# A change to a kernel

A Trainium2 kernel in Tile. Each change is traced through the code before it is run; then its result is given, and at the end why.

## The inputs

From the reference program:

~~~python
D_MODEL = 1024
BATCH = 1
SEQ = 1024
DEPTH = 2
N_MIXERS = 2
N_ATTN_LAYERS = (DEPTH + 1) // 2
N_HGRN_LAYERS = DEPTH // 2
ATTN_HEAD_DIM = 64
ATTN_HEADS = D_MODEL // ATTN_HEAD_DIM
DILATED_PATTERNS = ((128, 1), (512, 4), (2048, 16))
N_GROUPS = len(DILATED_PATTERNS)
ROPE_THETA = 10000.0
HGRN_EXPAND = 128
HGRN_HEADS = D_MODEL // HGRN_EXPAND
HGRN_DK = HGRN_EXPAND
HGRN_DV = D_MODEL // HGRN_HEADS
HGRN_CHUNK = 64
D_FF = 4 * D_MODEL
LN_EPS = 1e-5
RMS_EPS = 1e-6
DEEPNORM_ALPHA = (2 * DEPTH) ** 0.25
DEEPNORM_BETA = (8 * DEPTH) ** -0.25
kernel_name = 'hybrid_dilated_attn_hgrn2_deepnorm'
F32 = jnp.float32
_drawn_inputs = setup_inputs
def setup_inputs(seed: int = 0) -> dict:
    key = jax.random.key(seed)
    ks = jax.random.split(key, 13)
    d_attn_in = N_GROUPS * 3 * ATTN_HEADS * ATTN_HEAD_DIM
    d_attn_out = ATTN_HEADS * ATTN_HEAD_DIM
    d_hgrn_in = 2 * HGRN_HEADS * HGRN_DK + HGRN_HEADS * HGRN_DV
    d_hgrn_out = HGRN_HEADS * HGRN_DV
    nrm = lambda k, shape, scale: jax.random.normal(k, shape, F32) * scale
    return {
        'x': nrm(ks[0], (BATCH, SEQ, D_MODEL), 1.0),
        'attn_w_in': nrm(ks[1], (N_ATTN_LAYERS, D_MODEL, d_attn_in), D_MODEL ** -0.5),
        'attn_w_out': nrm(ks[2], (N_ATTN_LAYERS, d_attn_out, D_MODEL), d_attn_out ** -0.5 * DEEPNORM_BETA),
        'hgrn_w_in': nrm(ks[3], (N_HGRN_LAYERS, D_MODEL, d_hgrn_in), D_MODEL ** -0.5),
        'hgrn_w_out': nrm(ks[4], (N_HGRN_LAYERS, d_hgrn_out, D_MODEL), d_hgrn_out ** -0.5 * DEEPNORM_BETA),
        'hgrn_norm_g': 1.0 + nrm(ks[5], (N_HGRN_LAYERS, d_hgrn_out), 0.02),
        'lb_logits': nrm(ks[6], (DEPTH, HGRN_HEADS * HGRN_DK), 0.1),
        'ln_mix_g': 1.0 + nrm(ks[7], (DEPTH, D_MODEL), 0.02),
        'ln_mix_b': nrm(ks[8], (DEPTH, D_MODEL), 0.02),
        'ln_ffn_g': 1.0 + nrm(ks[9], (DEPTH, D_MODEL), 0.02),
        'ln_ffn_b': nrm(ks[10], (DEPTH, D_MODEL), 0.02),
        'ffn_w_up': nrm(ks[11], (DEPTH, D_MODEL, D_FF), D_MODEL ** -0.5),
        'ffn_w_down': nrm(ks[12], (DEPTH, D_FF, D_MODEL), D_FF ** -0.5 * DEEPNORM_BETA),
    }
def setup_inputs(seed=0):
    import zlib
    import numpy as np
    out = dict(_drawn_inputs(seed))
    spreads = {}
    factors = {'hgrn_norm_g': 60.239, 'lb_logits': 8.0}
    for name, (base, spread) in spreads.items():
        noise = np.random.default_rng([zlib.crc32(name.encode()), seed]).standard_normal(out[name].shape)
        drawn = base * np.exp(spread * noise) if base else spread * noise
        out[name] = __import__('jax').numpy.asarray(drawn.astype(out[name].dtype))
    for name, factor in factors.items():
        out[name] = (out[name] * factor).astype(out[name].dtype)
    return out
~~~

## The kernel

This version passes the check below. Parts that the changes do not touch are left out, as marked.

~~~python
import math
from contextlib import ExitStack
import concourse.bass as bass
import concourse.tile as tile
from concourse import mybir
from concourse.masks import make_identity
from concourse._compat import with_exitstack
F32 = mybir.dt.float32
F32R = mybir.dt.float32r
U8 = mybir.dt.uint8
AF = mybir.ActivationFunctionType
ALU = mybir.AluOpType
AX = mybir.AxisListType
P = 128
D = 1024
S = 1024
NK = D // P
HD = 64
NPAIR = 8
DIL = (1, 4, 16)
GORD = (2, 1, 0)
NG = 3
FF = 4096
NFF = FF // P
ALPHA = 4 ** 0.25
LN_EPS = 1e-5
RMS_EPS = 1e-6
CH = 64
NCH = S // CH
NSLOT = 49
LOWZ = -43.0
NPRE = 2
PREA = 3
SPILL = (6, 5)
NKA = (6, 7)
EARLY = (2, 0)
FIRSTW = {0: ((0, 3), (1, 3)), 1: ((0, 4), (1, 4)), 2: ((0, 5), (2, 0), (1, 5), (3, 0), (4, 0), (2, 1), (5, 0)),
          3: ((3, 1), (4, 1), (0, 6), (5, 1), (1, 6)), 4: ((0, 7),), 5: ((1, 7), (0, 8), (0, 9), (1, 8)),
          6: ((1, 9), (0, 10), (0, 11))}
NWARM = 24
NSUM = (0, 1, 2, 3, 5)
FIRSTO = (30, 34)
NAHEAD = 8
NSTAY = 4
LATE = ({1: 5, 4: 6, 8: 4, 11: 7}, {1: 4, 4: 5, 8: 6, 11: 7})
LOADUP = 6
SPLITUP = 3
HOLD = 5
LOADDN = 8
SPLITDN = 2
FIRSTDN = 3
SPLIT3 = 4
SHIFT = 4
LOADW = 8
SPLITW = 5
UNIT0 = 3
KEEP = {9: 2, 11: 3, 13: 4, 15: 5, 18: 6}
RESIDENT = 2
MIX = ((20, 21, 21, 24, 25, 28, 28, 30, 30, 32, 32, 34, 34, 35),
       (30, 31, 33, 34, 35, 38, 38, 40, 40, 42, 42, 44, 44, 45))
STATS = ((12, 13, 15), (22, 23, 25))
ROPES = ((-5, -3, -3, -1, 1, 2), (5, 7, 7, 9, 11, 11))
ROPES0 = ((-5, -2, -1, 2), (-4, 0, 1, 4))
PLAIN = ((0, 1, 1), (0, 0, 1), (0, 2, 1), (0, 1, 0), (0, 0, 0), (0, 2, 0), (1, 1, 1), (1, 1, 0))
# ... lines 65 to 71 stand in the diff
OFFS = ((1, 3, 5, 7, 9, 11), (11, 13, 15, 17, 19, 22))
@with_exitstack
def trunk_kernel(
    ctx: ExitStack,
    tc: tile.TileContext,
    x: bass.AP,
    xT: bass.AP,
    w_attn: bass.AP,
    w_attn_out: bass.AP,
    w_hgrn: bass.AP,
    w_hgrn_out: bass.AP,
    hgrn_g: bass.AP,
    lb_logits: bass.AP,
    ln_mix_g: bass.AP,
    ln_mix_b: bass.AP,
    ln_ffn_g: bass.AP,
    ln_ffn_b: bass.AP,
    w_up: bass.AP,
    w_down: bass.AP,
    cos_t: bass.AP,
    sin_t: bass.AP,
    masks: bass.AP,
    cmask: bass.AP,
    smask: bass.AP,
    bsel: bass.AP,
    out: bass.AP,
):
    nc = tc.nc
    cp = ctx.enter_context(tc.tile_pool(name="cp", bufs=1))
    up = ctx.enter_context(tc.tile_pool(name="up", bufs=NSLOT))
    wp = ctx.enter_context(tc.tile_pool(name="wp", bufs=3))
    sp = ctx.enter_context(tc.tile_pool(name="sp", bufs=4))
    ps = ctx.enter_context(tc.tile_pool(name="ps", bufs=1, space=bass.MemoryType.PSUM))
    dp = ctx.enter_context(tc.tile_pool(name="dp", bufs=1, space=bass.MemoryType.DRAM))
    def U(name, dt=F32):
        return up.tile([P, 1024], dt, name=name, tag="u")
    def bank(tag, name):
        return ps.tile([P, 512], F32, name=name, tag=tag, bufs={"mm": 3, "s": 2, "pt": 2, "o": 1}[tag])
    def small(shape, name, bufs=4, dt=F32):
        return sp.tile(shape, dt, name=name, tag=name, bufs=bufs)
    act = nc.scalar.activation
    class in_order:
        def __init__(self, engines):
            self.engines = engines
        def __enter__(self):
            self.first = len(nc.cur_bb.bb.instructions)
        def __exit__(self, *_):
            before = {}
            for i in list(nc.cur_bb.bb.instructions)[self.first:]:
                if i.engine in self.engines:
                    if i.engine in before:
                        tc.add_manual_dep(i, before[i.engine], mybir.DependencyInfo(
                            mybir.DependencyClass.NoSync, mybir.DependencyReason.DATA), reason="in_order")
                    before[i.engine] = i.name
    def latest():
        return list(nc.cur_bb.bb.instructions)[-1]
    def behind(i, names):
        for name in names:
            tc.add_manual_dep(i, name, mybir.DependencyInfo(
                mybir.DependencyClass.NoSync, mybir.DependencyReason.DATA), reason="behind")
    ahead_of = {"rows": [], "begin": []}
    nc.scalar.preload_act_table_set("natural_log_exp_and_others")
    ident = cp.tile([P, P], F32, name="ident")
    make_identity(nc, ident)
    warm = bank("s", "warm")
    for n in range(NWARM):
        nc.tensor.transpose(warm[:, n % 4 * P:(n % 4 + 1) * P], ident, ident)
    eps_ln = cp.tile([P, 1], F32, name="eps_ln")
    nc.gpsimd.memset(eps_ln, LN_EPS)
    eps_rms = cp.tile([P, 1], F32, name="eps_rms")
    nc.gpsimd.memset(eps_rms, RMS_EPS)
    one = cp.tile([P, 1], F32, name="one")
    nc.gpsimd.memset(one, 1.0)
    def split(raw, hi, lo):
        act(hi, raw, AF.Copy)
        nc.vector.tensor_sub(lo, raw, hi.bitcast(F32))
    def w_load(ap, name, raw=None):
        if raw is None:
# ... lines 150 to 155 left out
    class XT:
        def __init__(self, name):
            self.hi = [U(name + "h", F32R) for _ in range(NK // 2)]
            self.lo = [U(name + "l", F32R) for _ in range(NK // 2)]
        def h(self, k, c=slice(0, 512)):
            return self.hi[k // 2][:, (k % 2) * 512 + c.start:(k % 2) * 512 + c.stop]
        def l(self, k, c=slice(0, 512)):
# ... lines 163 to 174 left out
    def rows(ps_t, a, w, t, dm, ks, start, stop):
        n = len(ks)
        for i, k in enumerate(ks):
            ah, al = a[k]
            wh, wl = w[k][:2]
            c = slice(dm * 512, dm * 512 + 512)
# ... lines 181 to 183 left out
    def bcast_rows(ap, name):
        t = U(name)
        nc.sync.dma_start(t, ap.rearrange("(o d) -> o d", o=1).broadcast_to([P, D]))
        return t
    def ln_math(z, gB, bB, store=None, sums=False):
        mv = small([P, 2], "lnmv")
        if sums:
            a = small([P, 4], "lnsum")
# ... lines 192 to 196 left out
            nc.vector.tensor_scalar(mv[:, 1:2], a[:, 2:3], a[:, 3:4], 1.0 / D, op0=ALU.add, op1=ALU.mult)
            nc.vector.scalar_tensor_tensor(z, z, a[:, 1:2], gB, op0=ALU.add, op1=ALU.mult)
        else:
            st = small([P, 2, 6], "lnst")
# ... lines 201 to 203 left out
            nc.vector.scalar_tensor_tensor(z, z, mv[:, 0:1], gB, op0=ALU.subtract, op1=ALU.mult)
        w = small([P, 4], "lnw")
# ... lines 206 to 208 left out
        nc.vector.tensor_scalar(w[:, 2:3], mv[:, 1:2], LN_EPS, r, op0=ALU.add, op1=ALU.mult)
        nc.vector.tensor_scalar(w[:, 2:3], w[:, 2:3], r, -0.5, op0=ALU.mult, op1=ALU.mult)
        nc.vector.tensor_scalar(w[:, 3:4], w[:, 2:3], 1.5, r, op0=ALU.add, op1=ALU.mult)
        if store is not None:
            for i in range(2):
                c = slice(i * 512, i * 512 + 512)
                nc.vector.scalar_tensor_tensor(z[:, c], z[:, c], w[:, 3:4], bB[:, c], op0=ALU.mult, op1=ALU.add)
                nc.sync.dma_start(store[:, c], z[:, c])
            return
        nc.vector.scalar_tensor_tensor(z, z, w[:, 3:4], bB, op0=ALU.mult, op1=ALU.add)
# ... lines 219 to 234 left out
    def ln_tr(t, z, xs):
        x_ = xs[t // 4]
        c = slice((t % 4) * P, (t % 4) * P + P)
# ... lines 238 to 243 left out
    class Fast:
        def __init__(self, name):
            self.name, self.parts, self.raw, self.seen = name, {}, {}, []
        def tiles(self, n):
            if n not in self.parts:
                self.parts[n] = ([U(f"{self.name}{n}h", F32R) for _ in range(2)],
                                 [U(f"{self.name}{n}l", F32R) for _ in range(2)])
# ... lines 251 to 259 left out
        def add(self, t, z):
            half, c = t // 4, slice((t % 4) * P, (t % 4) * P + P)
# ... lines 262 to 286 left out
            if half == 1:
# ... lines 288 to 292 left out
                yield
# ... lines 294 to 296 left out
                yield
# ... lines 298 to 307 left out
            yield
# ... lines 309 to 314 left out
    def attention(pre, hc):
        out_of = []
        def evict(*args, **kw):
            act(*args, **kw)
# ... lines 319 to 329 left out
        L, R = slice(0, 512), slice(512, 1024)
        xtd = dp.tile([7, 2, P, 2048], F32, name="xtd")
        opT, xr, xc = {}, {}, {}
        def load_x(b, q, cs=(slice(0, 1024),)):
# ... lines 334 to 337 left out
        def combine_x(name, x, y, eng):
            xc[name] = [U("x" + name) for _ in range(2)]
            for q in range(2):
                eng.tensor_sub(xc[name][q], x[q], y[q])
        def combine_T(i):
# ... lines 343 to 345 left out
            elif i == 4:
# ... lines 347 to 361 left out
        def make_T(i, between=None):
# ... lines 363 to 365 left out
            hi = [U("xh", F32R) for _ in range(2)]
            lo = [U("xl", F32R) for _ in range(2)]
# ... lines 368 to 380 left out
        def get_T(m, n):
# ... lines 382 to 393 left out
            opT[m][n] = [U("xhl"[0] + "hl"[n], F32R) for _ in range(2)]
# ... lines 395 to 410 left out
        def split_w_(n):
# ... lines 412 to 421 left out
            elif i == 7:
                v.tensor_sub(a[2], a[0], a[2])
            elif i == 4:
# ... lines 425 to 438 left out
        mdram = dp.tile([NPAIR, NG, 2, 2, S], F32, name="mdram")
# ... lines 440 to 465 left out
        def pieces(pr, g, qT, kT, vT, og, sS, tail):
# ... lines 467 to 483 left out
            def qk(*tiles):
                sb = [bank("s", "s") for _ in range(2)]
                at, c0 = {}, 0
                for b in sum(tiles, ()):
                    prev = has_prev(b)
                    n = 192 if prev else 128
                    at[b] = slice(c0, c0 + n)
                    c0 += n
                    for a in range(2):
                        k0 = (b - 1) * P + a * 64 if prev else b * P
                        for h in range(2):
                            r = slice(h * HD, (h + 1) * HD)
                            nc.tensor.matmul(sb[h][a * 64:a * 64 + 64, at[b]],
                                             qT[r, b * P + a * 64:b * P + a * 64 + 64], kT[r, k0:k0 + n],
                                             start=True, stop=True, skip_group_check=True)
                for tile_ in tiles:
                    whole = wp.tile([P, 512], F32, name="p", tag="p")
                    st["p", tile_] = whole
                    for i, b in enumerate(tile_):
# ... lines 503 to 506 left out
                        for h in range(2):
                            nm = sS[:, 0, h, b:b + 1]
                            nc.vector.tensor_tensor_reduce(p[h], sb[h][:, at[b]], m, -0.125, 3.0e38,
                                                           op0=ALU.add, op1=ALU.min, accum_out=nm)
# ... lines 511 to 513 left out
            def qk16(j):
                sb = [bank("s", "s") for _ in range(2)]
                whole = wp.tile([P, 512], F32, name="p", tag="p")
                blocks = [(b, cl, slice((b % 4 * 2 + cl) * 64, (b % 4 * 2 + cl) * 64 + 64))
                          for b in range(4 * j, 4 * j + 4) for cl in range(2)]
                for b, cl, c in blocks:
                    q = slice(b * P + cl * 64, b * P + cl * 64 + 64)
                    for h in range(2):
                        r = slice(h * HD, (h + 1) * HD)
                        nc.tensor.matmul(sb[cl][(h ^ cl) * HD:(h ^ cl) * HD + HD, b % 4 * 64:b % 4 * 64 + 64],
                                         qT[r, q], kT[r, q], start=True, stop=True, skip_group_check=True)
                for b, cl, c in blocks:
                    nc.vector.tensor_tensor_reduce(whole[:, c], sb[cl][:, b % 4 * 64:b % 4 * 64 + 64],
                                                   mask[:, 320:384], -0.125, 3.0e38, op0=ALU.add, op1=ALU.min,
# ... lines 528 to 540 left out
            def pv16():
                o = [bank(tag, "o") for tag in ("o", "pt")]
                for b in range(8):
                    pts = st["pt", b // 4]
                    for cl in range(2):
                        r = slice(cl * 64, cl * 64 + 64)
# ... lines 547 to 564 left out
            def pv(*bs):
# ... lines 566 to 570 left out
                for b in bs:
                    pts = st.pop(("pt", b))
                    for a, h in ((a, h) for a in range(2) for h in range(2)):
                        f = slice(h * HD, (h + 1) * HD)
                        def v(shift, t, r=slice(0, P)):
# ... lines 576 to 601 left out
            def run(f, bs):
                return [lambda b=b: f(b) for b in bs]
            one = [(b,) for b in range(8)]
            if tail:
                return [
                    qks(*one[0:2]) + [vtrans, shift],
                    qks(*one[2:4]) + run(ptr, one[0:2]),
                    [lambda: pv(0, 1)] + qks(*one[4:6]) + run(ptr, one[2:4]),
                    [lambda: pv(2, 3)] + qks(*one[6:8]) + run(ptr, one[4:6]),
                    [lambda: pv(4, 5)] + run(ptr, one[6:8]),
# ... lines 612 to 614 left out
            if g == 2:
                return [run(qk16, (0,)) + [vtrans], run(qk16, (1,)) + run(ptr16, (0,)), run(ptr16, (1,)),
                        [pv16], [], []]
            if g == 1:
                return [qks((0, 2), (4, 6)) + [vtrans], [shift] + qks((1,), (3,)) + run(ptr, ((0, 2), (4, 6))),
                        qks((5,), (7,)) + run(ptr, ((1,), (3,))), first + run(ptr, ((5,), (7,))), [], second]
            return [qks(*one[0:2]) + [vtrans], [shift] + qks(*one[2:4]) + run(ptr, one[0:2]),
                    qks(*one[4:6]) + run(ptr, one[2:4]), first + qks(*one[6:8]) + run(ptr, one[4:6]),
                    run(ptr, one[6:8]), second]
        def combine_tr(pr, g, slot, ml, tail):
# ... lines 625 to 632 left out
            sr = small([P, P], "sr", 2)
            evict(sr[q0:q0 + 32], pt[q0:q0 + 32, 0:P], AF.Copy)
            yield
# ... lines 636 to 638 left out
            yield
# ... lines 640 to 648 left out
            yield
        def combine(pr, ml):
# ... lines 651 to 656 left out
            mn = small([16, P], "mn", 1)
# ... lines 658 to 662 left out
            yield
# ... lines 664 to 667 left out
            yield
# ... lines 669 to 674 left out
            yield
            v.tensor_sub(fl, l, fh.bitcast(F32))
            yield
# ... lines 678 to 684 left out
            yield
        def combine_mul(pr, og, hb):
            c = slice(hb * 512, hb * 512 + 512)
            acc = og[0]
            for g in GORD:
# ... lines 690 to 694 left out
                yield
            nc.vector.tensor_add(og[2][:, c], og[2][:, c], og[1][:, c])
            nc.vector.tensor_add(acc[:, c], acc[:, c], og[2][:, c])
            yield
# ... lines 699 to 704 left out
            yield
        oN = []
        fill = {}
        def at(slot, f):
            fill.setdefault(slot, []).append(f)
# ... lines 710 to 716 left out
        def product(n):
# ... lines 718 to 723 left out
            for k in range(4):
                wh, wl = w[:, k * P:(k + 1) * P], w[:, 512 + k * P:512 + (k + 1) * P]
                c = slice(k % 2 * 512, k % 2 * 512 + 512)
# ... lines 727 to 750 left out
            elif i == 1:
                v.tensor_add(c11, ox, p2)
            elif i == 6:
                evict(u2, ox, AF.Copy)
            elif i == 7:
                evict(u3, oy, AF.Copy)
            elif i == 4:
                evict(half_of(ey, 0, dy), oy, AF.Copy)
            elif i == 5:
# ... lines 760 to 764 left out
        def unit_work(gi, a, base):
            pr, g = groups[gi][a]
            if pr not in ml:
                ml[pr] = small([16, 2, NG, P], "ml", 1)
# ... lines 769 to 782 left out
            later = [lambda: [f() for f in work.pop(0)] for _ in range(5)]
            last = gi == len(groups) - 1
            trs = combine_tr(pr, g, slot, ml[pr], last)
            stats = [lambda: next(trs, None)] * 3
            mix = []
            if g == GORD[-1]:
                steps = combine(pr, ml[pr])
                mix = [lambda: next(steps, None)] * 5
                for hb in range(2):
                    muls = combine_mul(pr, ogs[pr], hb)
                    mix += [lambda muls=muls: next(muls, None)] * (4 + hb)
# ... lines 794 to 816 left out
        for n in range(len(seq)):
# ... lines 818 to 833 left out
            if n >= len(seq) - 2 * PREA - 1:
                next(early, None)
# ... lines 836 to 850 left out
            if n % 21 == 14:
                last = gi == len(groups) - 1
                base = n + 7
                work = [unit_work(gi, a, base) for a in range(2)]
                for a in range(2):
                    adds, rope_of, core, stats, mix = work[a]
                    steps = [f for t in range(2) for f in (lambda rope_of=rope_of, t=t: rope_of(t),
                                                           lambda adds=adds, t=t: adds[t][0](),
                                                           lambda adds=adds, t=t: adds[t][1]())]
                    if last:
                        both = [lambda f=f: (f[0](), f[1]()) for f in (steps[1:3], steps[4:6])]
                        tail.append(([steps[0], both[0], steps[3], both[1]], core, stats, mix))
                        continue
                    for k, f in zip(ROPES[a], steps):
                        at(base + k, f)
                    for k, f in enumerate(core):
                        at(base + UNIT0 + OFFS[a][k], f)
                    for k, f in zip(STATS[a], stats):
                        at(base + k, f)
                    for k, f in zip(MIX[a], mix):
                        at(base + k, f)
                if last:
                    for a in range(2):
                        for k, f in list(zip(ROPES0[a], tail[a][0])):
                            if k < -1:
                                at(base + k, f)
# ... lines 877 to 881 left out
        (ra, ca, sa, _), (rb, cb, sb_, mx) = tail
# ... lines 883 to 888 left out
    class Out:
# ... lines 890 to 896 left out
        def pre_steps(self, oN):
# ... lines 898 to 902 left out
            def steps():
                for k in range(PREA):
# ... lines 905 to 908 left out
                    yield
                    self.split_k(k, 0)
                    yield
            return steps()
        def split_w(self, k, dm):
            hi, lo, raw = self.w[k]
            c = slice(dm * 512, dm * 512 + 512)
# ... lines 916 to 921 left out
        def load(self, k, oN, h):
# ... lines 923 to 926 left out
            c = slice(h * 512, h * 512 + 512)
# ... lines 928 to 940 left out
    def outproj_ln(pr, oN, fill, resid, gB_ap, bB_ap, keep, weights):
# ... lines 942 to 946 left out
        for k in range(NK):
            a[k] = (lambda t, k=k: xo[t // 4].h(k, slice((t % 4) * P, (t % 4) * P + P)),
                    lambda t, k=k: xo[t // 4].l(k, slice((t % 4) * P, (t % 4) * P + P)))
# ... lines 950 to 976 left out
        def stage_a(tiles, ks):
            os = [bank("mm", "pmm") for _ in tiles]
            steps = [(k, i) for k in ks for i in range(len(tiles))]
            if len(tiles) == 3:
                steps[2:6] = [steps[n] for n in (3, 4, 2, 5)]
            for k, i in steps:
                rows(os[i], a, w, *tiles[i], (k,), k == ks[0], k == ks[-1])
                tick()
            for (t, dm), o in zip(tiles, os):
                c = slice(dm * 512, dm * 512 + 512)
                nc.vector.scalar_tensor_tensor(z[t][:, c], z[t][:, c], ALPHA, o, op0=ALU.mult, op1=ALU.add)
# ... lines 988 to 999 left out
        def second(n):
            for _ in range(n):
# ... lines 1002 to 1049 left out
        def tr(t):
            for _ in xn.add(t, z[t]):
                pass
        def fin(t, dms=(0, 1)):
            load_z(t)
            for dm in dms:
                c = slice(dm * 512, dm * 512 + 512)
# ... lines 1057 to 1063 left out
                if fresh:
                    nc.vector.scalar_tensor_tensor(z[t][:, c], z[t][:, c], ALPHA, o, op0=ALU.mult, op1=ALU.add)
# ... lines 1066 to 1107 left out
        for n, t in LATE[pr.mixer].items():
            steps = xn.add(t, z[t])
            for i in range(3):
                late[n + i] = lambda steps=steps: next(steps, None)
        return xn, late
    def ffn(li, res, gB_ap, bB_ap, last, pre=None):
        hd = hds[li]
        SRC = ("A11", "A12", "S4", "A22", "S1", "S2", "S3")
        NB = ("11", "21", "22", "T4", "T1", "T2", "T3")
        NP = NFF // 2
        v, g = nc.vector, nc.gpsimd
        L, R = slice(0, 512), slice(512, 1024)
# ... lines 1120 to 1123 left out
        st = [{} for _ in range(NP)]
        def key(p, half, i):
            return p, half, p < NAHEAD and i < 3
        def load_up(n):
# ... lines 1128 to 1130 left out
            if i == 6 and NSTAY <= p < NAHEAD:
                t = st[p]["a"] = U("upa")
                nc.sync.dma_start(t[:, L], p1d[li, p])
                nc.sync.dma_start(t[:, R], hd[0, p])
# ... lines 1135 to 1139 left out
        def split_up(n):
# ... lines 1141 to 1152 left out
            if i in (6, 7):
# ... lines 1154 to 1159 left out
                else:
                    v.tensor_sub(c1, a11, a21)
                    v.tensor_sub(c2, a12, comb[p][6])
                    comb[p].update({7: c1, 3: c2})
# ... lines 1164 to 1185 left out
        def store(p, n, ap):
            nc.sync.dma_start(hd[SRC.index(n), p], ap)
# ... lines 1188 to 1192 left out
        def product_up(n):
# ... lines 1194 to 1206 left out
            elif i == 2:
# ... lines 1208 to 1217 left out
            elif i == 7:
# ... lines 1219 to 1223 left out
            elif i == 5 and p >= NAHEAD:
# ... lines 1225 to 1227 left out
            elif i == 4:
                v.tensor_add(c21, o, pair_tile(p, "c")[0])
                square(p, "A12", c21)
            elif i == 3:
# ... lines 1232 to 1239 left out
        def sum_up(n):
            for f, o_, a_, b_, p, name in [sums.pop(0) for _ in range(min(n, len(sums)))]:
                f(o_, a_, b_)
                store(p, name, o_)
        ORD = (1, 6, 7, 5, 4, 2)
        PASS = ((0, 1), (2,), (3,))
        steps = [(i, j, (0, 1, 2, 3)) for i in ORD for j in range(NP)]
        steps += [(3, j, qs) for qs in PASS for j in range(NP)]
# ... lines 1248 to 1252 left out
        def load_down(n):
            if n >= len(steps):
                return
            i, j, qs = steps[n]
# ... lines 1257 to 1259 left out
            if i == 3:
                w = len(qs) * P
                js = 1024 // w
                if j % js == 0:
                    many[qs] = U("d3")
                    nc.sync.dma_start(many[qs].rearrange("p (j c) -> p j c", c=w),
                                      hd[i - 1, j:j + js, :, qs[0] * P:qs[0] * P + w].rearrange("j p c -> p j c"))
# ... lines 1267 to 1275 left out
            nc.sync.dma_start(t, hd[i - 1, j])
            if i == 1:
                nc.sync.dma_start(held(1, j), top[:, L])
            elif i == 6:
                nc.sync.dma_start(r, bot[:, R])
            elif i in (2, 4):
# ... lines 1282 to 1284 left out
        def split_down(n):
            if n >= len(steps):
# ... lines 1287 to 1295 left out
        def split_step(n):
            i, j, qs = steps[n]
# ... lines 1298 to 1311 left out
            elif i == 4:
                v.tensor_sub(r, r, held(2, j))
            elif i == 5:
                r = held(1, j)
            elif i == 7:
                r = held(3, j)
            elif i == 6:
# ... lines 1319 to 1326 left out
        cur = {}
        def product_down(n):
            i, j, qs = steps[n]
            sh, sl, T_ = ops[n]
            if j == 0 and i in (1, 5):
                cur["x"] = [bank(t, "pdx") for t in ("mm", "mm", "mm", "o")]
            if j == 0 and i in (6, 2):
                cur["y"] = [bank(t, "pdy") for t in ("s", "s", "pt", "pt")]
            o = cur["y" if i in (6, 7, 4, 2) else "x"]
# ... lines 1336 to 1352 left out
        def mix(t, c, other):
            v.scalar_tensor_tensor(z[t][:, c], z[t][:, c], ALPHA, other, op0=ALU.mult, op1=ALU.add)
# ... lines 1355 to 1371 left out
        def after(n):
            i, j, qs = steps[n]
            x_, y_ = cur.get("x"), cur.get("y")
# ... lines 1375 to 1381 left out
            if j == NP - 1:
# ... lines 1383 to 1385 left out
                elif i == 6:
                    for q in range(4):
                        v.tensor_add(piece("u2", q), y_[q], piece("p1", q))
                elif i == 7:
# ... lines 1390 to 1393 left out
                elif i == 5:
# ... lines 1395 to 1398 left out
                elif i == 4:
# ... lines 1400 to 1402 left out
                elif i == 2:
# ... lines 1404 to 1411 left out
                elif qs == PASS[0]:
# ... lines 1413 to 1419 left out
                elif qs == PASS[1]:
# ... lines 1421 to 1432 left out
            elif todo:
# ... lines 1434 to 1441 left out
        xf, late = yield
# ... lines 1443 to 1465 left out
        for n in range(len(steps)):
            if not last and steps[n] == (3, 0, PASS[0]):
# ... lines 1468 to 1471 left out
            if n + SPLIT3 < len(steps) and len(steps[n + SPLIT3][2]) == 1:
# ... lines 1473 to 1482 left out
    def hgrn_consts():
# ... lines 1484 to 1505 left out
        v.tensor_scalar(oml, lb, -1.0, 1.0, op0=ALU.mult, op1=ALU.add)
# ... lines 1507 to 1511 left out
        def cut(t, src, name):
# ... lines 1513 to 1515 left out
            v.tensor_scalar(m, m, -1.0, 1e30, op0=ALU.add, op1=ALU.mult)
# ... lines 1517 to 1519 left out
        v.tensor_scalar(dd, oml, -1.0, 1.0, op0=ALU.mult, op1=ALU.add)
# ... lines 1521 to 1531 left out
        v.tensor_scalar(g, g, -0.5 / P, None, op0=ALU.mult)
# ... lines 1533 to 1537 left out
    class GateW:
# ... lines 1539 to 1541 left out
        def ask(self):
            hd, t = self.order[0]
            self.raw = U("wr")
            nc.sync.dma_start(self.raw, w_hgrn[t * 8 + hd])
        def prefetch(self, i):
            if i < len(self.order) and i not in self.loaded:
                hd, t = self.order[i]
                self.loaded[i] = w_load(w_hgrn[t * 8 + hd], "w", self.raw if i == 0 else None)
    def hgrn(xs, late, consts, pre, gw):
# ... lines 1551 to 1554 left out
        sm = U("smask")
        nc.sync.dma_start(sm, smask)
        order, loaded, prefetch = gw.order, gw.loaded, gw.prefetch
        def head_pieces(hd, kd, kd2, qd, vT, dec, oNt):
# ... lines 1559 to 1563 left out
                        b = j * 4 + i
                        nc.tensor.transpose(pt[:, i * P:(i + 1) * P], src[:, b * P:(b + 1) * P], ident)
                    act(src[:, j * 512:(j + 1) * 512], pt, AF.Copy)
                st[name] = src
            def amat():
                s = bank("s", "as")
                for c in range(NCH):
                    x, cc = c % 2 * CH, slice(c * CH, (c + 1) * CH)
                    nc.tensor.matmul(s[x:x + CH, c // 2 * CH:c // 2 * CH + CH], kd[:, cc], qd[:, cc],
                                     start=True, stop=True, skip_group_check=True)
                for x in (slice(0, CH), slice(CH, P)):
                    nc.vector.copy_predicated(aTt[x].rearrange("p (t c) -> p t c", c=P)[:, :, x],
                                              cm[x].rearrange("p (t c) -> p t c", c=CH),
                                              s[x].rearrange("p (t c) -> p t c", c=CH))
            def kv(j):
                if j == 0:
                    st["S"] = [U("stA"), U("stB")]
                kb = [bank("s" if j else "pt", "kvps") for _ in range(2)]
                cs = [c for c in range(j * 8, j * 8 + 8) if c < NCH - 1]
                for c in cs:
                    r = slice((c % 2) * CH, (c % 2) * CH + CH)
                    t = c // 2
                    for m in range(2):
                        nc.tensor.matmul(kb[c % 2][m * CH:m * CH + CH, (t % 4) * P:(t % 4 + 1) * P],
                                         st["k2n"][r, t * P + m * CH:t * P + m * CH + CH],
                                         st["vn"][r, t * P:(t + 1) * P], start=True, stop=True, skip_group_check=True)
                for c in cs:
                    dst = state(c + 1)
                    kvc = kb[c % 2][:, (c // 2 % 4) * P:(c // 2 % 4 + 1) * P]
                    if c == 0:
                        nc.vector.tensor_copy(dst, kvc)
                    else:
                        nc.vector.scalar_tensor_tensor(dst, state(c), dec[:, c:c + 1], kvc,
                                                       op0=ALU.mult, op1=ALU.add)
            def state(c):
                return st["S"][c // 8][:, (c % 8) * P:(c % 8 + 1) * P]
            def omat(j):
                o = bank("o" if j == 0 else "s", "ho")
                for i in range(4):
                    t = j * 4 + i
                    cs = slice(i * P, (i + 1) * P)
                    both = [(c, o[(c % 2) * CH:(c % 2) * CH + CH, cs]) for c in (2 * t, 2 * t + 1)]
                    for c, oc in both:
                        nc.tensor.matmul(oc, aTs[j][:, i * P + (c % 2) * CH:i * P + (c % 2) * CH + CH],
                                         st["vn"][:, t * P:(t + 1) * P], start=True, stop=c == 0,
                                         skip_group_check=True)
                    for c, oc in both:
                        if c:
                            nc.tensor.matmul(oc, qd[:, c * CH:(c + 1) * CH], state(c), start=False, stop=True,
                                             skip_group_check=True)
                sq = wp.tile([P, 512], F32, name="sq", tag="p")
                w = small([P, 4, 4], "rms")
                for i in range(4):
                    act(sq[:, i * P:(i + 1) * P], o[:, i * P:(i + 1) * P], AF.Square, accum_out=w[:, 0, i:i + 1])
                act(w[:, 1], w[:, 0], AF.Ln, bias=eps_rms, scale=1.0 / P)
                act(w[:, 1], w[:, 1], AF.Exp, scale=-0.5)
                nc.vector.scalar_tensor_tensor(w[:, 2], w[:, 0], P * RMS_EPS, w[:, 1], op0=ALU.add, op1=ALU.mult)
                nc.vector.tensor_mul(w[:, 2], w[:, 2], w[:, 1])
                nc.vector.scalar_tensor_tensor(w[:, 3], w[:, 2], -3.0 * P, w[:, 1], op0=ALU.add, op1=ALU.mult)
                on = wp.tile([P, 512], F32, name="on", tag="pts", bufs=4)
                nc.vector.tensor_mul(on.rearrange("p (t e) -> p t e", e=P), o.rearrange("p (t e) -> p t e", e=P),
                                     w[:, 3].unsqueeze(2).broadcast_to([P, 4, P]))
                st["on", j] = on
            def otr(j):
                on = st.pop(("on", j))
                pt = bank("o" if j else "pt", "opt")
                for i in range(4):
                    nc.tensor.transpose(pt[:, i * P:(i + 1) * P], on[:, i * P:(i + 1) * P], ident)
                act(oNt[:, j * 512:(j + 1) * 512], pt, AF.Identity, scale=gT[:, hd:hd + 1])
                if hd < SPILL[1] and j == 1:
                    nc.sync.dma_start(ond[1, hd], oNt)
            amats = [amat]
            keys = lambda: trans(kd2, "k2n")
            return [
                [lambda: trans(vT, "vn")] + (amats + [keys] if hd else [keys] + amats),
                [lambda: kv(0)],
                [lambda: omat(0), lambda: kv(1)],
                [lambda: omat(1)],
# ... lines 1642 to 1678 stand in the diff
        def at(pos, f):
            fill.setdefault(pos, []).append(f)
        def block(hd, t):
            if t not in e[hd]:
                e[hd][t] = U(("qe", "ze", "vTh")[t])
            return e[hd][t]
        def pieces(hd, steps):
            oNt = U("oN")
            oN.append(ond[1, hd] if hd < SPILL[1] else oNt)
            c = cur[hd]
            for pos, fs in zip(steps, head_pieces(hd, c["kd"], c["kd2"], c["qd"], e[hd][2], c["dec"], oNt)):
                for f in fs:
                    at(pos, f)
        raw_x, T = {}, {}
        def load_x(b):
            half, k0 = int(b[1]) - 1, (int(b[0]) - 1) * 4
            raw_x[b] = [U("xr" + b) for _ in range(2)]
            for q in range(2):
                for t in range(4):
                    nc.sync.dma_start(raw_x[b][q].rearrange("p (k c) -> p k c", c=512)[:, :, t * P:(t + 1) * P],
                                      xtr[4 * half + t].rearrange("p (k c) -> p k c", c=P)[:, k0 + 2 * q:k0 + 2 * q + 2])
        def diff(out_, x_, y_, eng):
            for q in range(2):
                eng.tensor_sub(raw_x[out_][q], raw_x[x_][q], raw_x[y_][q])
        def add(out_, x_, y_, eng):
            for q in range(2):
                eng.tensor_add(raw_x[out_][q], raw_x[x_][q], raw_x[y_][q])
        def operand(name, src):
            hi, lo = [U(name + "h", F32R) for _ in range(2)], [U(name + "l", F32R) for _ in range(2)]
            for q in range(2):
                split(raw_x[src][q], hi[q], lo[q])
            del raw_x[src]
            T[name] = hi, lo
        v = nc.vector
        at(6, lambda: (load_x("12"), load_x("11"), load_x("22")))
        at(8, lambda: (diff("11", "12", "11", v), diff("12", "22", "12", v)))
        at(10, lambda: (diff("22", "11", "22", v), load_x("21")))
        at(11, lambda: operand("T1", "11"))
        at(12, lambda: add("21", "21", "22", v))
        at(13, lambda: operand("T2", "22"))
        at(15, lambda: operand("T3", "12"))
        at(17, lambda: operand("T4", "21"))
        def run(pos):
            for f in fill.pop(pos, []):
                f()
        raw_w, comb, H = {}, {}, {}
        L, R = slice(0, 512), slice(512, 1024)
        def load_pair(p):
            if p < len(PAIRM):
                (ha, ta), (hb, tb) = PAIRM[p]
                da, db = w_hgrn[ta * 8 + ha], w_hgrn[tb * 8 + hb]
                wa, wb, wc = raw_w[p] = [U("w" + n) for n in "abc"]
                nc.sync.dma_start(wb[:, L], db[:, L])
                nc.sync.dma_start(wa, da)
                nc.sync.dma_start(wb[:, R], db[:, R])
        def sums(p, step):
            if p >= len(PAIRM):
                return
            ha, ta = PAIRM[p][0]
            da = w_hgrn[ta * 8 + ha]
            wa, wb, wc = raw_w[p]
            db = w_hgrn[PAIRM[p][1][1] * 8 + PAIRM[p][1][0]]
            if step == 0:
                act(wc[:, L], wb[:, L], AF.Copy, scale=-1.0)
                nc.gpsimd.dma_start(wb[:, L], db[:, R], accum_op=ALU.add)
            elif step == 1:
                act(wc[:, R], wb[:, L], AF.Copy, scale=-1.0)
                nc.gpsimd.dma_start(wc[:, R], da[:, L], accum_op=ALU.add)
                nc.gpsimd.dma_start(wc[:, L], da[:, L], accum_op=ALU.add)
            else:
                nc.gpsimd.dma_start(wa[:, R], wc[:, R], accum_op=ALU.add)
        def split_pair(n):
            if n >= len(SEQM):
                return
            p, i = SEQM[n]
            wa, wb, wc = raw_w[p]
            src = {1: wa[:, L], 2: wa[:, R], 6: wc[:, R], 5: wb[:, L], 7: wc[:, L], 3: wa[:, R], 4: wb[:, R]}[i]
            H[n] = U("H", F32R)
            split(src, H[n][:, L], H[n][:, R])
            if i == 2:
                sums(p, 2)
        acc = {}
        def product(n):
            p, i = SEQM[n]
            x_, y_ = (block(*b) for b in PAIRM[p])
            k_ = "A" if i in (1, 6, 7, 4) else "B" if i == 2 else "C"
            begin, end = i in (1, 2, 5), i in (4, 2, 3)
            if begin:
                acc[k_] = bank("mm", "pmm")
            o, w = acc[k_], H.pop(n)
            hi, lo = T[{1: "11", 2: "21", 3: "22", 4: "T4", 5: "T1", 6: "T2", 7: "T3"}[i]]
            for k in range(4):
                wh, wl = w[:, k * P:(k + 1) * P], w[:, 512 + k * P:512 + (k + 1) * P]
                c = slice(k % 2 * 512, k % 2 * 512 + 512)
                nc.tensor.matmul(o, wh, hi[k // 2][:, c], start=begin and k == 0, stop=False, skip_group_check=True)
                nc.tensor.matmul(o, wh, lo[k // 2][:, c], start=False, stop=False, skip_group_check=True)
                nc.tensor.matmul(o, wl, hi[k // 2][:, c], start=False, stop=end and k == 3, skip_group_check=True)
            c = {1: x_[:, L], 2: x_[:, L], 6: x_[:, R], 3: x_[:, R], 5: y_[:, R], 7: y_[:, R], 4: y_[:, L]}[i]
            if i in (2, 7, 3):
                v.tensor_add(c, o, c)
            else:
# ... lines 1780 to 1786 stand in the diff
                pieces(hd, [pos + r for r in rel])
        prefetch(0)
        for n, (hd, t, h) in enumerate(PLAIN):
            bi = order.index((hd, t))
            for i in range(3) if n == 0 else [bi, bi + 1]:
                prefetch(i)
            d = block(hd, t)
            o = proj(loaded[bi], xs[h])
            act(d[:, h * 512:(h + 1) * 512], o, AF.Copy)
            run(2 * n)
            run(2 * n + 1)
            if late:
                late.pop(0)()
            if hd == 0:
                gate(hd, t, e[hd], cur[hd], slice(h * 512, h * 512 + 512))
            elif n == len(PLAIN) - 1:
                gate(hd, t, e[hd], cur[hd], slice(0, S))
            if n == 4:
                load_pair(0)
            if n == 5:
                pieces(0, PIECES0)
# ... lines 1808 to 1815 stand in the diff
        for n, (p, i) in enumerate(SEQM):
            if i == 1:
                load_pair(p + 1)
            if i == 5:
                sums(p + 1, 0)
            if i == 7:
                sums(p + 1, 1)
# ... lines 1823 to 1832 stand in the diff
            f.send(args)
        except StopIteration as e:
            return e.value
    ond = dp.tile([2, NK, P, S], F32, name="ond")
    hds = [dp.tile([7, NFF // 2, P, 512], F32, name=f"hd{i}") for i in range(2)]
    p1d = dp.tile([2, NAHEAD, P, 512], F32, name="p1d")
    x1d = dp.tile([S, D], F32, name="x1d")
    x3d = dp.tile([S, D], F32, name="x3d")
    x5d = dp.tile([S, D], F32, name="x5d")
    xtr = dp.tile([8, P, D], F32, name="xtr")
    pr = Out(w_attn_out, "a", 0)
    hc = []
    oN, fill = attention(pr.pre_steps, hc)
    gw = GateW()
    f = ffn(0, x1d, ln_ffn_g[0], ln_ffn_b[0], False, (gw.ask, lambda: gw.prefetch(0)))
    xf, late = outproj_ln(pr, oN, fill, lambda t: x[t * P:(t + 1) * P, :],
                          ln_mix_g[0], ln_mix_b[0], x1d, lambda: next(f))
    hc = hc[0]
    xs, late = rest(f, xf, late)
    pr = Out(w_hgrn_out, "h", 1)
    oN, fill = hgrn(xs, late, hc, pr.pre, gw)
    f = ffn(1, x5d, ln_ffn_g[1], ln_ffn_b[1], True)
    xf, late = outproj_ln(pr, oN, fill, lambda t: x3d[t * P:(t + 1) * P, :],
                          ln_mix_g[1], ln_mix_b[1], x5d, lambda: next(f))
    rest(f, xf, late)
def _constants():
    import numpy as np
    f = np.float32
    half = HD // 2
    inv = (f(10000.0) ** (-np.arange(half, dtype=f) * f(2.0 / HD))).astype(f)
    ang = inv[:, None] * np.arange(S, dtype=f)[None, :]
    c, s = np.cos(ang).astype(f), np.sin(ang).astype(f)
    cos_t = np.concatenate([c, c, c, c], 0)
    sin_t = np.concatenate([-s, s, -s, s], 0)
    qi = np.arange(P)[:, None]
    kj = np.arange(P)[None, :]
    neg = f(-1.0e30)
    own = np.where(kj <= qi, f(0), neg)
    band = np.arange(192)[None, :] - qi % 64
    prev = np.where((band >= 0) & (band <= P), f(0), neg)
    pk = np.where(kj[:, :64] <= qi % 64, f(0), neg)
    masks = np.concatenate([prev, own, pk], 1).astype(f)
    cm = (kj[:, :CH] >= qi % CH).astype(f)
    cmask = np.tile(cm, (1, 8))
    sm = np.ones((P, S), f)
    sm[:, ::CH] = 0.0
    rows = np.arange(P)[:, None]
    bsel = np.concatenate([((rows // 4 == g) & (rows % 2 == np.arange(P)[None, :] // HD)).astype(f)
                           for g in range(NG)], 1)
    return {"cos_t": cos_t, "sin_t": sin_t, "masks": masks, "cmask": cmask, "smask": sm, "bsel": bsel}
def _arrays(inputs):
    import numpy as np
    i = {k: np.asarray(v) for k, v in inputs.items()}
    def cols(w):
        n = w.shape[-1] // P
        return w.reshape(NK, P, n, P).transpose(2, 1, 0, 3).reshape(n, P, NK * P)
    x = i["x"][0]
    xt = x.T.reshape(NK, P, 2, 512).transpose(2, 1, 0, 3).reshape(2, P, NK * 512)
    arr = {
        "x": x,
        "xT": xt,
        "w_attn": cols(i["attn_w_in"][0]),
        "w_attn_out": i["attn_w_out"][0].reshape(NK, P, D),
        "w_hgrn": cols(i["hgrn_w_in"][0]),
        "w_hgrn_out": i["hgrn_w_out"][0].reshape(NK, P, D),
        "hgrn_g": i["hgrn_norm_g"][0].reshape(8, P).T,
        "lb_logits": i["lb_logits"].reshape(2, 8, P).transpose(2, 0, 1),
        "ln_mix_g": i["ln_mix_g"],
        "ln_mix_b": i["ln_mix_b"],
        "ln_ffn_g": i["ln_ffn_g"],
        "ln_ffn_b": i["ln_ffn_b"],
        "w_up": np.stack([cols(i["ffn_w_up"][l]) for l in range(2)]),
        "w_down": i["ffn_w_down"].reshape(2, NFF, P, D),
    }
    arr.update(_constants())
    return {k: np.ascontiguousarray(v) for k, v in arr.items()}
def kernel(**inputs):
    import numpy as np
    import concourse.bacc as _bacc
# ... lines 1912 to 1916 left out
    args = [nc.dram_tensor(k, v.shape, _mybir.dt.from_np(v.dtype), kind="ExternalInput").ap()
            for k, v in arrays.items()]
    o = nc.dram_tensor("out_0_dram", (S, D), F32, kind="ExternalOutput").ap()
    with _tile.TileContext(nc) as tc:
        trunk_kernel(tc, *args, o)
    r = _run(nc, [arrays], core_ids=[0])
    return r.results[0]["out_0_dram"].reshape(1, S, D)
~~~

## The check

Each version is built for the chip and then run in the instruction-level simulator with its race detector on. The run must end, and the outputs must be finite and agree with the reference within bounds. A version can fail by a data race, a semaphore race, a deadlock, NaN or inf, wrong values, a read of memory that it has not written, or a refusal by the build. The simulator fills memory that was never written with NaN and refuses most reads of bytes that still belong to an earlier tile. Tile gives a tile its slot at its first write; tiles of one tag take their slots in the order in which the code first writes them, while other ready work may be reordered; a deadlock over slots is found when the kernel is built. The race detector takes semaphore waits and drains, with what follows from them, as order. Queue order serves between TensorE's matmuls and transposes, except in the row-tile case below; on another engine it does not order a compute instruction's write after an earlier compute instruction's read, whatever the distance. It also counts as data races, when nothing orders them, two engines on one PSUM bank and 32-partition quadrant, reads included; two matmuls from different row tiles of one tiling mode into one bank and quadrant; and two Pool instructions in which different Q7 cores both read or both write the same 16 partitions, the cores being counted from each operand's start partition. A wait on an engine's compute instruction covers its earlier compute instructions. Most reads of SBUF or PSUM bytes last written under another tensor's name are refused, padding included.

## Change 1, to the kernel above

~~~diff
--- before.py
+++ after.py
@@ -65,7 +65,8 @@
 PAIRM = [((1, 0), (1, 2))] + [b for m in (2, 4, 6) for b in (((m, 0), (m, 1)), ((m, 2), (m + 1, 1)),
                                                               ((m + 1, 0), (m + 1, 2)))]
 SEQM = [(p, i) for p in range(len(PAIRM)) for i in (1, 2, 5, 6, 7, 4, 3)]
-SPLITM = 2
+SPLITM = 3
+STEPS = (((3, 5, 6), (0, 1, 2, 3, 4)), ((0, 1, 2), (0, 1, 2, 3, 4)))
 PIECES0 = (14, 16, 18, 20, 22, 23)
 PIECES = ((1, 3, 4, 6, 8, 9), (3, 5, 6, 8, 10, 11))
 PIECES6 = (1, 2, 3, 5, 6, 7)
@@ -1642,37 +1643,50 @@
                 [lambda: otr(0)],
                 [lambda: otr(1)],
             ]
-        def gate(hd, t, e, cur, c):
+        def gate_steps(hd, t, e, cur, c):
             n = c.stop - c.start
             cv = slice(c.start // CH, c.stop // CH)
+            v = nc.vector
             if t == 1:
                 if "a" not in cur:
                     cur.update(a=U("a1"), kd=U("ls"), kd2=e[1], dec=small([P, NCH], "dec", 2))
                 z, a1, ls, dec = cur["kd2"][:, c], cur["a"][:, c], cur["kd"][:, c], cur["dec"][:, cv]
-                nc.vector.tensor_scalar(z, z, LOWZ, None, op0=ALU.max)
+                v.tensor_scalar(z, z, LOWZ, None, op0=ALU.max)
                 act(a1, z, AF.Exp, scale=-1.0)
+                yield
                 act(ls, a1, AF.Ln, scale=lb[:, hd:hd + 1], bias=one)
                 act(a1, a1, AF.Ln, bias=one)
-                nc.vector.tensor_sub(ls, ls, a1)
-                nc.vector.tensor_add(z, z, a1)
-                nc.vector.tensor_tensor_scan(a1, sm[:, c], ls, 0.0, op0=ALU.mult, op1=ALU.add)
+                v.tensor_sub(ls, ls, a1)
+                yield
+                v.tensor_add(z, z, a1)
+                v.tensor_tensor_scan(a1, sm[:, c], ls, 0.0, op0=ALU.mult, op1=ALU.add)
+                yield
                 bl = a1.rearrange("p (c i) -> p c i", i=CH)[:, :, CH - 1:CH]
-                nc.vector.tensor_add(z, z, a1)
+                v.tensor_add(z, z, a1)
                 act(ls, z, AF.Exp, bias=C[:, hd:hd + 1], scale=-1.0)
+                yield
                 zv = z.rearrange("p (c i) -> p c i", i=CH)
-                nc.vector.tensor_tensor(zv, bl.broadcast_to([P, n // CH, CH]), zv, op=ALU.subtract)
+                v.tensor_tensor(zv, bl.broadcast_to([P, n // CH, CH]), zv, op=ALU.subtract)
                 act(z, z, AF.Exp, bias=C[:, hd:hd + 1])
                 act(dec, bl.rearrange("p c i -> p (c i)"), AF.Exp)
+                yield
             elif t == 0:
-                if "qd" not in cur:
-                    cur.update(qd=e[0], a3=U("a3"))
+                cur["qd"] = e[0]
+                if "a3" not in cur:
+                    cur["a3"] = U("a3")
                 q, a3 = cur["qd"][:, c], cur["a3"][:, c]
-                nc.vector.tensor_scalar(a3, q, LOWZ, None, op0=ALU.max)
+                v.tensor_scalar(a3, q, LOWZ, None, op0=ALU.max)
                 act(a3, a3, AF.Exp, scale=-1.0)
                 act(a3, a3, AF.Ln, bias=one)
-                nc.vector.tensor_sub(a3, cur["a"][:, c], a3)
+                yield
+                v.tensor_sub(a3, cur["a"][:, c], a3)
                 act(a3, a3, AF.Exp)
-                nc.vector.tensor_mul(q, q, a3)
+                yield
+                v.tensor_mul(q, q, a3)
+                yield
+        def gate(*args):
+            for _ in gate_steps(*args):
+                pass
         oN, fill = [], {}
         e = [{} for _ in range(8)]
         cur = [{} for _ in range(8)]
@@ -1780,7 +1794,13 @@
                 act(c, o, AF.Copy)
         def done(hd, t, pos):
             if t < 2:
-                gate(hd, t, e[hd], cur[hd], slice(0, S))
+                steps = gate_steps(hd, t, e[hd], cur[hd], slice(0, S))
+                if t == 0:
+                    cur[hd]["qd"] = e[hd][0]
+                elif "a" not in cur[hd]:
+                    cur[hd].update(a=U("a1"), kd=U("ls"), kd2=e[hd][1], dec=small([P, NCH], "dec", 2))
+                for k in STEPS[hd % 2][t] if hd < 7 or t else (0, 0, 0):
+                    at(pos + k, lambda steps=steps: next(steps, None))
             cur[hd][t, "done"] = True
             if all((t_, "done") in cur[hd] for t_ in (0, 2)):
                 rel = PIECES[hd % 2] if hd != 6 else PIECES6
@@ -1808,8 +1828,8 @@
                 sums(0, 0)
             if n == 6:
                 sums(0, 1)
-            if n >= len(PLAIN) - 2:
-                split_pair(n + 2 - len(PLAIN))
+            if n >= len(PLAIN) - SPLITM:
+                split_pair(n + SPLITM - len(PLAIN))
         T["11"], T["21"] = [(xs[0].hi[i:i + 2], xs[0].lo[i:i + 2]) for i in (0, 2)]
         T["22"] = xs[1].hi[2:4], xs[1].lo[2:4]
         base = 2 * len(PLAIN)
@@ -1823,10 +1843,10 @@
             if n == len(SEQM) - 4:
                 pre(oN)
             product(n)
-            run(base + n)
             split_pair(n + SPLITM)
             if i in (3, 4):
                 done(*PAIRM[p][i == 4], base + n)
+            run(base + n)
         return oN, [[]] + [fill[k] for k in sorted(fill)]
     def rest(f, *args):
         try:
~~~

### Trace

1. The diff, in order.
 - `SPLITM` goes 2 to 3; a table `STEPS` is new.
 - `gate` becomes the generator `gate_steps` with `yield`s; `gate` drains it. Tiles: `a1`, `ls`, `a3` (tag `u`), `dec` (tag `dec`, 2 buffers), `e[0]`, `e[1]`.
 - `done` no longer runs the gate; it creates `a1`, `ls`, `dec`, sets `qd`, and queues pieces with `at(pos + k, ...)`.
 - In the PLAIN loop, `split_pair` starts at trip 5 instead of 6.
 - In the SEQM loop, `run(base + n)` moves behind `split_pair` and `done`. Tag `u` carries one more `H`.

2. Do the piece counts match the yields? For `t == 1` the segments end after the Exp of `a1`, the `tensor_sub` into `ls`, the scan, the Exp into `ls`, and the Exp into `dec`: five, and `(0, 1, 2, 3, 4)` has five entries. For `t == 0` they end after the Ln, the Exp and the `tensor_mul`: three, and `(3, 5, 6)`, `(0, 1, 2)`, `(0, 0, 0)` each have three. Nothing is left unissued. The lambda binds `steps=steps`, so each head keeps its own generator.

3. Can a queued position already be past? `done` runs at `pos = base + n` before `run(base + n)`, so offset 0 is still taken. Had `run` stayed above, offset 0 would have been stranded; the moved line closes this.

4. First trips. `base = 2 * len(PLAIN)` = 16. Pair 0 is (1,0),(1,2): `done(1,2)` at n=5, `done(1,0)` at n=6, pos 22. Gate pieces go at 22, 23, 24; `PIECES[1]` puts head 1 at 25, 27, 28, 30, 32, 33. `qd` is final at 24 and first read by `amat` at 25. Head 1's `t=1` is gated in full on the last PLAIN trip, so `kd`, `kd2`, `dec` exist.

5. Middle trips. Head 2: `done(2,1)` at n=12, pos 28, pieces 28 to 32. `done(2,0)` at n=13, pos 29, pieces 32, 34, 35. The second reads `cur["a"]` at 34, and the scan wrote it at 30. `done(2,2)` at n=20, pos 36: pieces begin at 37, after `qd` (35), `kd` (31), `kd2` and `dec` (32). Head 3: `t=1` at 35 to 39, `t=0` from pos 43 at 43 to 45, pieces from 46. Heads 4 and 5 repeat this 21 later twice over: 49 to 53, then 53, 55, 56, pieces from 58; 56 to 60, then 64 to 66, pieces from 67.

6. Last trips. Head 6: `done(6,1)` at n=54, pos 70, pieces 70 to 74; `done(6,0)` at 71, pieces 74, 76, 77; `PIECES6` from pos 78 starts at 79. Head 7: `t=1` at 77 to 81; `done(7,0)` at n=69, pos 85, offsets all 0, run in that same trip; its head pieces start at 88, in the returned list. No gate step spills past 85.

7. Does `pieces` find its keys when called? It reads `c["kd"]`, `c["kd2"]`, `c["qd"]`, `c["dec"]` at the call. `done` sets `qd` for `t == 0` and the rest for `t == 1` eagerly, and the latter always precedes. The generator's guards `if "a" not in cur` then skip a second allocation. Closed.

8. Is a product block complete when gated? The second of a pair is finished at i=4 (halves from 5, 7 and 4), the first at i=3 (1, 2, 6, 3). `done` follows those products. Closed.

9. Does earlier splitting read weights before their sums? In PLAIN, trip 5 runs `sums(0, 0)` and splits `wa[:, L]` (loaded at trip 4). Trip 6 runs `sums(0, 1)`, then splits i=2 from plain `wa[:, R]` and runs `sums(p, 2)`, whose `wc[:, R]` was just formed. Trip 7 splits `wb[:, L]`, already summed. In steady state, pair p+1's i=2 split falls at index 5 of pair p, after `sums(p + 1, 1)` at index 4; its i=5 split falls at index 6, after `sums(p + 1, 0)` at index 2. Each source keeps its meaning. The accumulating DMAs and their readers touch tiles whose dependences Tile tracks.

10. Does moving `run` behind the split break an operand? Position 17 makes `T["T4"]` at n=1; `product(5)` reads it. Position 15 is in PLAIN. Closed.

11. `dec` has two buffers. `dec` of head 3 is written at 39 and takes head 1's slot, last read by `kv(1)` at 28; head 2's lives to 40. Head 4's is written at 53, after 40; head 7's at 81, after head 5's `kv(1)` at 70. No cycle.

12. Slots of tag `u`, 49. Operands in SEQM: `xs[0]` 8, half of `xs[1]` 4, `T1` to `T4` 16, so 28, and `sm` makes 29.
 - n=1, pos 17: raw `21` 2, `raw_w[0]` wa and wb 2 (its `wc` had its last split in this trip), `raw_w[1]` 2, `H` 3, block (1,0) 1, head 1's `kd2`, `ls`, `a1` 3, head 0's `qd`, `kd2`, `vT`, `stA` 4: 46.
 - n=2, pos 18: `raw_w[0]` 2, `raw_w[1]` 3, `H` 3, blocks 2, head 1 3, head 0 with `stB` 5: 47.
 - n=14, pos 30: raw 3 + 2, `H` 3, block 1, head 2's two blocks, `a1`, `ls` 4, head 1's `qd`, `vT`, `stA`, `stB` 4: 46.
 - n=23, pos 39: raw 2 + 3, `H` 3, blocks 2, head 3's three, head 2's `qd`, `kd2`, `vT`, `stA` 4: 46.
 The longer life of `a1` and the third `H` cost about two slots. Some tiles are left out, so the total is not exact; the printed tiles fit.

13. Late: from n=63 no `load_pair` adds tiles, which leaves room for `oN` of heads 5 and 6 and what `pre(oN)` loads at n=66. Its body is left out; the raw pairs are gone by then (the last split is at n=66), so pressure falls.

14. Engines: each gate instruction is unchanged in operands and engine, none touches PSUM, and `v` is `nc.vector`. Splitting only interleaves them with others. The Trainium skill's VectorE page warns that a same-engine read-after-write needs a semaphore; Tile generates those from the accesses, and every carrier here is a pool tile. The bank use of `product`, `amat`, `kv`, `omat` is unchanged in tags and quadrants; bank order within a tag follows the code.

15. Weighing. No read precedes its write, no step is lost, and the accumulating sums stay in order. The riskiest new access is `v.tensor_sub(a3, cur["a"][:, c], a3)` run apart from the scan; the offsets (3, 5, 6) against (0 to 4), one position earlier, close it (34 after 30). The remaining risk is a slot deadlock on tag `u` from unprinted tiles. The forecast is a pass.

Verdict before the run: it passes the check (chance of passing: 85 in 100).

### Result

The version passed the check.

## Why change 1 passed

A near version read memory that it had not written, or went out of bounds:

~~~text
RuntimeError: Attempt to read data for sbuf tensor oN_19407 (id: 2311) accessed memory that's potentially conflicting with
  - qe_18947 (line 108, id: 2275)
~~~

From that version to this one:

~~~diff
--- before.py
+++ after.py
@@ -1800,9 +1800,9 @@
                 elif "a" not in cur[hd]:
                     cur[hd].update(a=U("a1"), kd=U("ls"), kd2=e[hd][1], dec=small([P, NCH], "dec", 2))
-                for k in STEPS[hd % 2][t]:
+                for k in STEPS[hd % 2][t] if hd < 7 or t else (0, 0, 0):
                     at(pos + k, lambda steps=steps: next(steps, None))
             cur[hd][t, "done"] = True
             if all((t_, "done") in cur[hd] for t_ in (0, 2)):
-                rel = PIECES[hd % 2]
+                rel = PIECES[hd % 2] if hd != 6 else PIECES6
                 pieces(hd, [pos + r for r in rel])
         prefetch(0)
~~~

The place most easily broken is the end of the loop. `done(7,0)` comes in the last trip, n=69, at pos 85, and whatever is queued later is returned through `[[]] + [fill[k] for k in sorted(fill)]`, to be run inside the output projection.

The passing lines keep that list as it was. `(0, 0, 0)` puts head 7's three `t == 0` pieces at 85, and `run(base + n)`, now behind `done`, takes them in that trip. `PIECES6` puts head 6 at 79, 80, 81, 83, 84, 85, so its `otr` writes are issued too. Only head 7's six entries remain, 88, 90, 91, 93, 95, 96, as before the change.

In the near version, `STEPS[1][0]` gave 85, 86, 87, and `PIECES[0]` gave head 6 79, 81, 82, 84, 86, 87. Both `otr` of head 6 left the loop, and two extra keys set head 7's pieces back by two entries.

The message then shows an `oN` tile read where the bytes were last written as `qe`: part of `oN` had not been written yet. Which head's `oN` it was is not named; head 6 or 7 is likely, since the reading lines are left out. The rule, from the checker's text, is that most reads of SBUF or PSUM bytes last written under another tensor's name are refused.

On a chip. No chip run of this version is shown, and a pass in the simulator leaves that open.

The trace in hindsight. The forecast was right. Step 6 decided it with correct numbers: head 6 starts at 79 and head 7's gate ends at 85. It did not carry this on to when the projection reads `oN`, and never compared the returned list with the earlier one, so the near version's fault stayed outside the trace.

Step 13 is false: "leaves room for `oN` of heads 5 and 6" from n=63. Head 5's `otr(0)` is at 64 + 10 = 74, so its `oN` is first written at n=58; only head 6's, at 84 (n=68), comes later. Its "the raw pairs are gone by then" is false too: at n=66 `pre(oN)` stands before `split_pair(n + SPLITM)`, whose last split still reads `wa[:, R]` of pair 9.

Step 12 miscounts as well. `kv(0)` at c = 7 already writes `state(8)`, which lies in `stB`, so the counts at n=1 and n=23 are one short (47 each). At n=14 `stA` had its last read at 28, so that count is one too many (45). The printed tiles still fit in 49.

The pass settles the slot doubt of steps 12 and 13, which rested on left-out tiles.

To carry over. When work is spread over later loop positions, list what is still queued after the last trip, and compare the list handed to the next stage with the old one, including the tiles that stage reads.
